# A change to a kernel

A Trainium2 kernel in Tile. Each change is traced through the code before it is run; then its result is given, and at the end why.

## The inputs

From the reference program:

~~~python
D_MODEL = 1024
BATCH = 1
SEQ = 1024
DEPTH = 2
RNN_WIDTH = 1024
RNN_BLOCKS = 16
RNN_CONV = 4
LRU_C = 8.0
NSA_HEADS = 16
NSA_KV_HEADS = 4
HEAD_DIM = 64
GQA_REP = NSA_HEADS // NSA_KV_HEADS
CMP_BLOCK = 32
CMP_STRIDE = 16
CMP_HIDDEN = 128
SLC_BLOCK = 64
SLC_TOPK = 4
WINDOW = 256
Q_CHUNK = 64
FORCE_BONUS = 1.0e4
ROPE_THETA = 500000.0
ROPE_DIM = HEAD_DIM // 4
SC_WIDTH = D_MODEL
SC_CONV = 3
D_FF = 2816
FFN_CONV = 3
EPS = 1e-6
NEG = -1e30
AB_SPLITS = (RNN_WIDTH, RNN_WIDTH, NSA_HEADS * HEAD_DIM) + (NSA_KV_HEADS * HEAD_DIM,) * 6 + (3 * NSA_HEADS,)
AB_IN = sum(AB_SPLITS)
AB_MIX = RNN_WIDTH + NSA_HEADS * HEAD_DIM
kernel_name = 'hybrid_rglru_nsa_shortconv_trunk'
~~~

The reference program's inputs, by name, type and shape:

~~~text
x: float32 [1, 1024, 1024]
c: float32 [1, 1024]
mod_w: float32 [2, 1024, 6144]
mod_b: float32 [2, 6144]
norm_mix_pre: float32 [2, 1024]
norm_mix_post: float32 [2, 1024]
norm_ffn_pre: float32 [2, 1024]
norm_ffn_post: float32 [2, 1024]
ab_w_in: float32 [1, 1024, 4656]
ab_conv_w: float32 [1, 4, 1024]
ab_conv_b: float32 [1, 1024]
lru_w_r: float32 [1, 16, 64, 64]
lru_b_r: float32 [1, 1024]
lru_w_i: float32 [1, 16, 64, 64]
lru_b_i: float32 [1, 1024]
lru_lam: float32 [1, 1024]
cmp_pe_k: float32 [1, 32, 64]
cmp_pe_v: float32 [1, 32, 64]
cmp_wk1: float32 [1, 2048, 128]
cmp_wk2: float32 [1, 128, 64]
cmp_wv1: float32 [1, 2048, 128]
cmp_wv2: float32 [1, 128, 64]
ab_w_out: float32 [1, 2048, 1024]
sc_w_in: float32 [1, 1024, 3072]
sc_conv_w: float32 [1, 3, 1024]
sc_conv_b: float32 [1, 1024]
sc_w_out: float32 [1, 1024, 1024]
ffn_w_gate: float32 [2, 1024, 2816]
ffn_w_up: float32 [2, 1024, 2816]
ffn_conv_w: float32 [2, 3, 2816]
ffn_conv_b: float32 [2, 2816]
ffn_w_down: float32 [2, 2816, 1024]
~~~

## The kernel

This version passes the check below. Parts that the changes do not touch are left out, as marked.

~~~python
import math
from contextlib import ExitStack
import itertools
import numpy as np
import concourse.bass as bass
import concourse.tile as tile
from concourse import mybir
from concourse._compat import with_exitstack
FT = mybir.dt.float32
FR = mybir.dt.float32r
BF = mybir.dt.bfloat16
AF = mybir.ActivationFunctionType
OP = mybir.AluOpType
# ... lines 14 to 17 left out
D = 1024
# ... lines 19 to 22 left out
FF = 2816
NF = FF // 128
# ... lines 25 to 28 left out
EPS = 1e-6
# ... lines 30 to 44 left out
def _unit_order():
# ... lines 46 to 48 left out
    for k in range(8):
        order += [("modk", k, h) for h in range(2)]
        order += [("ab", j) for j, after in zip((24, 25, 36), (1, 2, 3)) if after == k]
    later = mod(0, 2, 4, 3)
    ab = [("ab", 28), ("ab", 29), ("k1", 0), ("k1", 1)]
    ab += [("ab", j) for j in (26, 27, 32)] + [("v1", 0), ("v1", 1)]
    ab += [("ab", j) for j in (33, 16, 17, 18, 19, 20, 21, 22, 23, 34, 35)]
    ab += [("ab", 0), ("ab", 8)]
    for j in range(7):
        ab += [("ab", j + 1), ("lru", j), ("ab", 9 + j)]
    ab += [("lru", 7), ("ab", 30), ("ab", 31)]
    for n, u in enumerate(ab):
        order.append(u)
        if u[0] == "ab" and later and n > 0:
            order.append(later.pop(0))
# ... lines 64 to 66 left out
    def out(kind, n):
        for th in range(2):
            order.extend(kind + (dh, fp) for dh in range(2) for fp in range(n // 2))
    def ffn(i, mods):
        for f in range(NF):
            order.extend([("fg", i, f), ("fu", i, f)])
            for _ in range(2 if f % 8 == 7 else 1):
                if mods and f > 0:
                    order.append(mods.pop(0))
        order.extend(mods)
        out(("fd", i), NF)
    ffn(0, mod(0, 5) + mod(1, 1, 0))
    mods = mod(1, 2, 4, 3)
    for c in range(4):
        for us in ((8 + 2 * c, 16 + 2 * c), (9 + 2 * c, 17 + 2 * c), (2 * c, 2 * c + 1)):
            order.extend(("sc", u) for u in us)
            if c > 0 or us[0] > 8:
                order.extend(mods.pop(0) for _ in range(2))
# ... lines 85 to 89 left out
UNIT_AT = {u: i for i, u in enumerate(dict.fromkeys(UNITS))}
GATES = ("ab", 36)
# ... lines 92 to 96 left out
class K:
# ... lines 98 to 102 left out
    def pool(self, name, bufs=1, **kw):
        return self.tc.tile_pool(name=name, bufs=bufs, reuse_waits="tile", **kw)
# ... lines 105 to 107 left out
    def pool_sub(self, out, a, b):
        self.nc.gpsimd.tensor_tensor(out, a, b, op=OP.subtract)
# ... lines 110 to 127 left out
    def w_pump(self, ahead):
        upto = min(len(UNITS), self.w_next + ahead)
        while True:
            moved = False
            while self.w_dma_n < len(UNITS) and self.w_room():
# ... lines 133 to 142 left out
            while self.w_split_n < upto and self.w_split_n < self.w_dma_n:
# ... lines 144 to 153 left out
                st = self.w_st.pop(i)
                if UNITS[i] == GATES:
                    h3, s3 = (x.rearrange("p (k n) -> p k n", n=128) for x in (hi, st))
                    self.nc.scalar.copy(h3[:, :, :64], s3[:, :, :64])
                    self.pool_sub(h3[:, :, 64:], s3[:, :, :64], h3[:, :, :64].bitcast(FT))
# ... lines 159 to 163 left out
                self.nc.scalar.copy(hi, st)
                for c in (slice(0, 512), slice(512, 1024)):
                    self.pool_sub(lo[:, c], st[:, c], hi[:, c].bitcast(FT))
# ... lines 167 to 182 left out
    def w_free(self, i, pump=0):
        if _is_raw(UNITS[i]):
            self.w_done.add(i)
            self.w_st.pop(i)
        else:
            self.w_hl.pop(i)
# ... lines 189 to 191 left out
    def mod_unit(self, i, v, k):
# ... lines 193 to 200 left out
        if k == 7:
            macc = self.macc
            def columns():
                m = self.psbig().rearrange("p a (b n) -> p (a b) n", n=128)
# ... lines 205 to 209 left out
            self.mod_due.append(columns)
    def mods_here(self, limit=99):
        n = 0
        while n < limit and self.w_next < len(UNITS) and _is_mod(UNITS[self.w_next]):
            self.mod_unit(*UNITS[self.w_next][1:])
            n += 1
            if n % 8 == 5 and self.mod_due:
                self.mod_due.pop()()
        if self.mod_due:
            self.mod_due.pop()()
    def mod_col(self, gain, i, v):
        c = self.p_sm.tile([128, 8], FT, name="rowc", bufs=2)
        self.nc.vector.scalar_tensor_tensor(c, self.modc[:, i, v * 8:v * 8 + 8], 1.0, self.col(gain, 0, 8), op0=OP.add, op1=OP.mult)
        return c
    def row(self, out, gain, i, v):
        nc = self.nc
        c = self.mod_col(gain, i, v)
        for h in range(2):
            ps = self.ps1()
            for k in range(4):
                nc.tensor.transpose(ps[:, k * 128:(k + 1) * 128], c[:, 4 * h + k:4 * h + k + 1].to_broadcast([128, 128]), self.ident)
            nc.scalar.copy(out[:, h * 512:(h + 1) * 512], ps)
    def rstd(self, x, junk):
        nc = self.nc
        v = self.p_sm.tile([128, 1], FT, name="rs_v", bufs=8)
        nc.scalar.activation(junk, x, AF.Square, accum_out=v)
        nc.vector.tensor_scalar(v, v, 1.0 / D, EPS, op0=OP.mult, op1=OP.add)
        r = self.p_sm.tile([128, 1], FT, name="rs_r", bufs=8)
        nc.gpsimd.tensor_tensor(r, v, self.mhalf, op=OP.pow)
        return r
    def bnd1(self, tt, rowG, src, dst, x, last=False):
        nc = self.nc
        s = slice(tt * 128, (tt + 1) * 128)
        nc.sync.dma_start(x, src[s, :])
        y = self.y[tt]
        r = self.rstd(y, self.junk())
        nc.vector.tensor_tensor(y, y, rowG, op=OP.mult)
        nc.vector.scalar_tensor_tensor(x, y, r, x, op0=OP.mult, op1=OP.add)
        nc.sync.dma_start(dst[s, :], x)
        if not last:
            r = self.rstd(x, self.junk())
            nc.scalar.activation(y, x, AF.Copy, scale=r)
    def proj(self, w, ps, m=128, halves=(0, 1)):
        hi, lo = w
# ... lines 254 to 260 left out
    def split(self, hi, lo, x, eng="pool", act=True):
        if act:
            self.nc.scalar.copy(hi, x)
        else:
            self.nc.vector.tensor_copy(hi, x)
        if eng == "pool":
            self.pool_sub(lo, x, hi.bitcast(FT))
        else:
            self.nc.vector.tensor_tensor(lo, x, hi.bitcast(FT), op=OP.subtract)
    def y_tile(self, n, name="y"):
        return self.p_y.tile([128, 1024], FT, name=name, tag=f"y{n}")
    def run(self):
        nc, tc, ctx, aps = self.nc, self.tc, self.ctx, self.aps
        self.p_c = ctx.enter_context(tc.tile_pool(name="const", bufs=1))
        self.p_sm = ctx.enter_context(tc.tile_pool(name="small", bufs=2))
# ... lines 276 to 283 left out
        self.mhalf = self.p_c.tile([128, 1], FT, name="mhalf")
        nc.vector.memset(self.mhalf, -0.5)
# ... lines 286 to 288 left out
        self.d_x = [self.p_d.tile([T, D], FT, name=f"d_x{i}") for i in range(3)]
# ... lines 290 to 294 left out
        self.d_act = [self.p_d.tile([n, 128, T], FT, name=f"d_act{i}") for i, n in enumerate((NF, 8, NF))]
# ... lines 296 to 309 left out
    def mixer_ab_in(self, es, es_kv):
# ... lines 311 to 317 left out
        self.psbig = lambda: p_ps.tile([128, 2, 512], FT, name="mm")
        self.ps1 = lambda: p_ps.tile([128, 2, 512], FT, name="mm")[:, 0, :]
# ... lines 320 to 325 left out
        with self.pool("wkA0") as p:
            xs = []
            xt = p.tile([128, 8, T], FT, name="xt")
            self.new_macc = lambda v: self.p_sm.tile([128, D], FT, name="macc", bufs=1)
            self.p_w0, self.n0 = p, 2
            for tt in range(NT):
                xs.append(p.tile([128, D], FT, name="xs", bufs=8))
# ... lines 333 to 339 left out
            xps = [self.psbig() for _ in range(3)]
            mps = self.psbig()
# ... lines 342 to 344 left out
            opened, ks, mas, wait = {}, [], {}, []
            def x_tile(tt):
                x = xs[tt]
                r = self.rstd(x, h_lo[:, tt, :])
# ... lines 349 to 355 left out
                nc.scalar.copy(xt[:, :, tt * 128:(tt + 1) * 128], psf)
            def mod_k(k, h, ui, w):
# ... lines 358 to 379 left out
                wait.append(k)
            def h_k(k):
                sc, sh = A[:, k:k + 1], self.modc[:, 0, k:k + 1]
                hf = p.tile([128, D], FT, name="xs", bufs=8)
                nc.scalar.activation(h_hi[:, k, :], xt[:, k, :], AF.Identity, scale=sc, bias=sh)
                nc.scalar.activation(hf, xt[:, k, :], AF.Identity, scale=sc, bias=sh)
                for s in (slice(0, 512), slice(512, 1024)):
                    self.pool_sub(h_lo[:, k, s], hf[:, s], h_hi[:, k, s].bitcast(FT))
                ks.append(k)
                for want in opened:
                    part(want, k)
            def part(want, k):
# ... lines 392 to 396 left out
                for n, (st, mv, m) in enumerate(parts):
# ... lines 398 to 400 left out
            def next_unit():
# ... lines 402 to 405 left out
                else:
                    opened[u] = (ui, w, self.psbig())
                    for k in ks:
# ... lines 409 to 411 left out
            while UNITS[self.w_next][0] == "modk" or len(opened) < 3:
                while len(wait) > 1:
                    h_k(wait.pop(0))
                next_unit()
            while wait:
                h_k(wait.pop(0))
# ... lines 418 to 421 left out
        nc.scalar.activation(spt[:, 1], spt[:, 0], AF.Exp, scale=-1.0)
# ... lines 423 to 445 left out
        def later(n, f):
            due.append((self.tick + n, next(seq), f))
# ... lines 448 to 454 left out
        def unit(want, m=128):
            ui, w = self.w_get(want)
            ps = self.psbig()
# ... lines 458 to 460 left out
        def step():
# ... lines 462 to 480 left out
        def kc_unit(b, t):
            if t == 0:
                kcs[b] = []
                for e in range(2):
                    x = kcp.tile([128, NG, KCW], FR, name=f"kc{e}")
                    nc.vector.tensor_copy(x[:, :, T - 1:], z[:, None, :KCW - T + 1].to_broadcast([128, NG, KCW - T + 1]))
                    kcs[b].append(x)
            hi, lo = kcs[b]
            if b == 0:
                ui, _, ps = opened[("ab", 24 + t)]
                self.w_free(ui)
            else:
                ps = unit(("ab", 26 + t))
            for s in range(2):
                for o in range(2):
                    src = flat(ps)[64 * s:64 * s + 64, o:]
                    r = slice(64 * o, 64 * o + 64)
                    g = 2 * t + s
                    nc.scalar.copy(hi[r, g, :T - o], src)
                    nc.vector.tensor_tensor(lo[r, g, :T - o], src, hi[r, g, :T - o].bitcast(FT), op=OP.subtract)
            step()
        def compress(b):
            kc = kcs[b]
            us = [self.w_get(("k1" if b == 0 else "v1", i)) for i in range(2)]
            ps = self.psbig()
# ... lines 506 to 528 left out
            def second():
                ps = self.psbig()
                if b == 0:
                    hi, lo = w2["wk2"]
                    o = ps[:, 0, :256]
                    for n, (st, m) in enumerate(((hi, gh), (hi, gl_), (lo, gh))):
                        nc.tensor.matmul(o, st, m, start=(n == 0), stop=(n == 2))
                    o = o.rearrange("p (g n) -> p g n", g=NG)
                    for s in range(2):
                        r = slice(64 * s, 64 * s + 64)
                        nc.scalar.copy(bdk[0][r, :, r], o[r])
                        nc.vector.tensor_tensor(bdk[1][r, :, r], o[r], bdk[0][r, :, r].bitcast(FT), op=OP.subtract)
                else:
                    hi, lo = w2["wv2"]
                    for g in range(NG):
                        sl = slice(g * 64, g * 64 + 64)
                        for n, (st, m) in enumerate(((gh, hi), (gh, lo), (gl_, hi))):
                            nc.tensor.matmul(ps[:64, 0, sl], st[:, sl], m, start=(n == 0), stop=(n == 2))
                    o = ps[:64, 0, :256].rearrange("p (g n) -> p g n", g=NG)
                    for r in (slice(0, 64), slice(64, 128)):
                        nc.scalar.copy(vcmp[r, :, 0], o)
                        nc.vector.tensor_tensor(vcmp[r, :, 1], o, vcmp[r, :, 0].bitcast(FT), op=OP.subtract)
            return second
        def k_unit(b, t):
            ps = unit(("ab", (28 if b == 0 else 32) + t))
            hi, lo = big("t1", FR), big("t2", FR)
            nc.scalar.copy(hi, flat(ps))
            nc.vector.tensor_tensor(lo, flat(ps), hi.bitcast(FT), op=OP.subtract)
            for e, x in enumerate((hi, lo)):
                for s in range(2):
                    nc.sync.dma_start(self.d_k[b, 2 * t + s, e], x[64 * s:64 * s + 64].bitcast(FT))
            step()
# ... lines 561 to 563 left out
        ui, _, ps = opened[GATES]
        self.w_free(ui)
        gl, g2 = big("t4"), big("t6")
        nc.scalar.copy(g2[:64], flat(ps)[64:])
        nc.vector.tensor_tensor(gl[:64], flat(ps)[:64], g2[:64], op=OP.add)
        nc.scalar.activation(gl[:64], gl[:64], AF.Sigmoid)
        def gates_t():
            ps = self.psbig()
            for tt in range(NT):
                nc.tensor.transpose(ps[:, 0, tt * 64:(tt + 1) * 64], gl[:64, tt * 128:(tt + 1) * 128], self.ident[:64, :64])
            nc.scalar.copy(gates, ps[:, 0, :].rearrange("p (t c) -> p t c", c=64)[:, :, :48])
        later(3, gates_t)
        step()
# ... lines 577 to 591 left out
        def rope(rows, n):
            xs = []
            for x in range(2):
                a = rp.tile([128, T], FT, name=f"ra{x}")
                b = rp.tile([128, T], FT, name="ru")
                nc.sync.dma_start(a[:n], rows(x, 0))
                nc.sync.dma_start(b[:n], rows(x, 1))
                self.pool_add(a[:n], a[:n], b[:n])
                xs.append(a)
            c, s = cs[:n, 0], cs[:n, 1]
            for x in range(2):
# ... lines 603 to 606 left out
                nc.vector.tensor_tensor(t[:n], t[:n], u[:n], op=OP.subtract if x == 0 else OP.add)
# ... lines 608 to 610 left out
                nc.sync.dma_start(rows(x, 0), hi[:n].bitcast(FT))
                nc.sync.dma_start(rows(x, 1), lo[:n].bitcast(FT))
# ... lines 613 to 616 left out
        def q_cmp(j, qh, ql):
            g = j // 2
            ps = self.psbig()
# ... lines 620 to 625 left out
            nc.scalar.copy(sT, flat(ps))
            def trans():
                ps = self.psbig()
# ... lines 629 to 639 left out
                nc.vector.tensor_tensor(s3, s3, mx[:, :, None].to_broadcast([128, 16, NCMP]), op=OP.subtract)
# ... lines 641 to 656 left out
                dst = self.d_pg[g, :, :, 2 * (j % 2):2 * (j % 2) + 2, :].rearrange("t p s n -> p t (s n)")
                nc.sync.dma_start(dst, pg.rearrange("p (t n) -> p t n", t=NT))
# ... lines 659 to 685 left out
        for j in range(8):
            ps = unit(("ab", 16 + j))
            hi, lo = big("t1", FR), big("t2", FR)
            nc.scalar.activation(hi, flat(ps), AF.Copy, scale=0.125)
            nc.vector.scalar_tensor_tensor(lo, flat(ps), 0.125, hi.bitcast(FT), op0=OP.mult, op1=OP.subtract)
            for b, x in enumerate((hi, lo)):
# ... lines 692 to 694 left out
            step()
        def flush():
            while due:
# ... lines 698 to 700 left out
        def v_unit(b, t, vt, mk_vx):
            ps = unit(("ab", (30 if b == 0 else 34) + t))
            nc.scalar.copy(vt, flat(ps))
            def v_t():
                ps = self.psbig()
# ... lines 706 to 708 left out
                src = psf.rearrange("p t (g d) -> p g t d", g=2)
                for gg in range(2):
                    vx = mk_vx().rearrange("p (t e d) -> p t e d", t=NT, e=2)
                    nc.scalar.copy(vx[:, :, 0, :], src[:, gg])
                    nc.vector.tensor_tensor(vx[:, :, 1, :], src[:, gg], vx[:, :, 0, :].bitcast(FT), op=OP.subtract)
                    nc.sync.dma_start(self.d_v[b, 2 * t + gg], vx.rearrange("p t e d -> p (t e d)").bitcast(FT))
            later(2-b, v_t)
            step()
# ... lines 717 to 725 left out
        def conv(j):
            ps = unit(("ab", j))
# ... lines 728 to 730 left out
            nc.scalar.activation(xc, X, AF.Identity, scale=cw(3), bias=self.col("ab_cb", j))
# ... lines 732 to 735 left out
            step()
            return xc, xh, xl
        def gate(j):
            ps = unit(("ab", 8 + j))
            gg = big("t4")
            nc.scalar.activation(gg, flat(ps), AF.Gelu_apprx_tanh)
            step()
            return gg
        def rnn(j, xc, xh, xl, gg):
# ... lines 745 to 749 left out
            for e, bias in enumerate(("b_r", "b_i")):
                ps = self.psbig()
                w = slice(128 * e, 128 * e + 128)
                for n, (st, mv) in enumerate(((bh, xh), (bh, xl), (bl, xh))):
# ... lines 754 to 757 left out
                gt.append(t)
            r, i = gt
            th = big("t7")
            nc.scalar.activation(th, r, AF.Tanh, scale=sp8[:, 1, j:j + 1])
            a = r
            nc.scalar.activation(a, r, AF.Exp, scale=sp8[:, 0, j:j + 1])
            w = big("t8")
            nc.scalar.activation(w, a, AF.Square)
# ... lines 766 to 775 left out
        nxt = conv(0), gate(0)
        for j in range(7):
            (x, gg), x1 = nxt, conv(j + 1)
            rnn(j, *x, gg)
            nxt = x1, gate(j + 1)
        rnn(7, *nxt[0], nxt[1])
# ... lines 782 to 793 left out
    def load_k(self, g):
        ks = []
        for b in range(2):
# ... lines 797 to 799 left out
            ks.append(t.bitcast(FR))
        self.KV[g] = [ks, None]
    def load_v(self, g):
        vs = []
        for b in range(2):
            t = self.p_kv.tile([128, NT, 2, HD], FT, name=f"v{b}", bufs=1)
            self.nc.sync.dma_start(t.rearrange("p t e d -> p (t e d)"), self.d_v[b, g])
            vs.append(t.bitcast(FR))
# ... lines 808 to 816 left out
    def attention(self, es):
# ... lines 818 to 824 left out
        self.junk = lambda: p2.tile([128, D], BF, name="junk")
        mk_pb = lambda: p2.tile([128, 1024], FT, name="pb", bufs=4)
# ... lines 827 to 829 left out
        for f in (mk_pb, self.junk, mk_ol, mk_of, mk_oc):
            f()
        p2.tile([128, 512], FT, name="dummy", bufs=1)
        self.ps1 = lambda: p_dn.tile([128, 512], FT, name="dn")
# ... lines 834 to 837 left out
        def y_half(tt, h, ps):
# ... lines 839 to 841 left out
            else:
                nc.scalar.copy(y, ps)
                self.y_has.add((tt, h))
        def down_half(tt, h, ws, ah, al, s):
            ps = p_dn.tile([128, 512], FT, name="dn")
            n, last = 0, 3 * len(ws) - 1
            for f, (hi, lo) in enumerate(ws):
# ... lines 849 to 858 left out
        def filler(c, ws):
            tts = [qt for _, qt in self.order[8 * c:8 * c + 8]]
            rn_load(c, tts[0])
            for n, tt in enumerate(tts):
                if n < 7:
                    rn_load(c, tts[n + 1])
                t = rn.pop((c, tt))
                for h in range(2):
                    yield lambda h=h, t=t, tt=tt: down_half(tt, h, ws, t[:, :, 0, :], t[:, :, 1, :], slice(0, 128))
        def score_steps(st):
# ... lines 869 to 874 left out
            ks = KV[g][0]
# ... lines 876 to 878 left out
            for hp in range(2):
                mx = p.tile([128, 2, 4], FT, name="mx", bufs=3)
                sm = p.tile([128, 2, 2], FT, name="sm", bufs=3)
                for hh in range(2):
                    h = 2 * hp + hh
                    P = mk_pb() if qt >= 4 else p.tile([128, 512], FT, name="ps", bufs=4)
                    W = p.tile([128, 384], FT, name="pw", bufs=8)
                    st["P"].append(P)
                    st["W"].append(W)
                    def scores(h=h, hh=hh, P=P, W=W, mx=mx, sm=sm):
                        prev = -3e38
                        for c0 in range(0, nk, 512):
                            n = min(512, nk - c0)
                            ps = p_s.tile([128, 512], FT, name="s")
                            for e in range(2):
                                nc.tensor.matmul(ps[:, :n], q[:, h, :], ks[0][:, e, c0:c0 + n], start=(e == 0), stop=(e == 1))
                            acc = mx[:, hh, c0 // 512:c0 // 512 + 1]
                            nc.vector.tensor_tensor_reduce(out=P[:, c0:c0 + n], in0=ps[:, :n], in1=bt[:, c0:c0 + n], scale=1.0,
                                                           scalar=prev, op0=OP.add, op1=OP.max, accum_out=acc)
                            prev = acc
                        ps = p_s.tile([128, 512], FT, name="s")
                        for e in range(2):
                            nc.tensor.matmul(ps[:, :nw], q[:, h, :], ks[1][:, e, w0:nk], start=(e == 0), stop=(e == 1))
                        accw = mx[:, hh, 2:3]
                        nc.vector.tensor_tensor_reduce(out=W[:, :nw], in0=ps[:, :nw], in1=win[:, 384 - nw:], scale=1.0,
                                                       scalar=-3e38, op0=OP.add, op1=OP.max, accum_out=accw)
# ... lines 905 to 907 left out
                        nc.scalar.activation(P[:, :nk], P[:, :nk], AF.Exp, bias=mx[:, hh, li:li + 1], accum_out=sm[:, hh, 0:1])
                        nc.scalar.activation(W[:, :nw], W[:, :nw], AF.Exp, bias=accw, accum_out=sm[:, hh, 1:2])
                    yield scores
                def norm(hp=hp, sm=sm):
                    nc.vector.reciprocal(sm, sm)
                    nc.vector.tensor_tensor(sm, sm, gates[:, qt, 4 * g + 2 * hp:4 * g + 2 * hp + 2, 1:3], op=OP.mult)
                    for hh in range(2):
                        P, W = st["P"][2 * hp + hh], st["W"][2 * hp + hh]
# ... lines 916 to 918 left out
        def pv_steps(st):
# ... lines 920 to 923 left out
            tiles = {}
            O = p_o.tile([128, 4, 128], FT, name="o")
            last = len(items) - 1
            def tr(n):
# ... lines 928 to 930 left out
                for h in range(4):
                    if kind == "c":
                        src = pg[:, h, :]
                    elif kind == "s":
                        src = st["P"][h][:, k * 128:(k + 1) * 128]
                    else:
                        src = st["W"][h][:, k * 128 - w0:k * 128 - w0 + 128]
                    nc.tensor.transpose(ps[:m, h, :], src, self.ident)
                hi = p2.tile([128, 4, 128], FR, name="pth", bufs=3)
                nc.scalar.copy(hi[:m], ps[:m])
                if kind == "c":
                    nc.vector.tensor_tensor(hi[m:], ps[:m], hi[:m].bitcast(FT), op=OP.subtract)
                    tiles[n] = (hi, None)
                else:
                    lo = p2.tile([128, 4, 128], FR, name="ptl", bufs=3)
                    nc.vector.tensor_tensor(lo, ps, hi.bitcast(FT), op=OP.subtract)
                    tiles[n] = (hi, lo)
            def pv(n):
                kind, k = items[n]
                hi, lo = tiles.pop(n)
# ... lines 951 to 954 left out
                if lo is not None:
# ... lines 956 to 965 left out
            nc.scalar.copy(ol, O[64:])
# ... lines 967 to 970 left out
            nc.scalar.copy(oc[:, 0], of)
            nc.vector.tensor_tensor(oc[:, 1], of, oc[:, 0].bitcast(FT), op=OP.subtract)
# ... lines 973 to 983 left out
        for _ in score_steps_run(score_steps(cur)):
            pass
        for n, (g, qt) in enumerate(units):
# ... lines 987 to 991 left out
            nxt = None
            sc = iter(())
            if n + 1 < len(units):
                if units[n + 1][0] != g:
                    load_k(g + 1)
                nxt = unit_load(*units[n + 1])
                sc = score_steps(nxt)
# ... lines 999 to 1005 left out
            for _ in pvs:
                k += 1
                while done_s < ns and done_s * npv <= k * ns:
# ... lines 1009 to 1012 left out
                while done_f < nf and (done_f + 1) * npv <= (k + 1) * nf:
# ... lines 1014 to 1021 left out
            for h in range(2):
                down_half(qt, h, ws, oc[:, 0], oc[:, 1], slice(0, 128))
            if g == NG - 1:
                if n % 8 == 0:
                    rowG = self.p_sm.tile([128, D], FT, name="macc", bufs=1)
                    self.row(rowG, "mix_post0", 0, 2)
                    bx = self.p_kv.tile([128, 2, T], FT, name="k0", bufs=2)
                if nxt:
                    self.bnd1(qt, rowG, aps["x"], self.d_x[0], bx[:, n % 2, :])
                else:
                    self.last = (qt, rowG)
            cur = nxt
        for x in wsr[NG - 1] + wsa[NG - 1]:
            self.w_free(x[0])
    def rest(self, es):
# ... lines 1037 to 1041 left out
        self.psbig = lambda: p_ps.tile([128, 2, 512], FT, name="mm")
        self.ps1 = lambda: p_ps.tile([128, 512], FT, name="one", bufs=6)
        self.junk = lambda: p_j.tile([128, D], BF, name="junk")
        half = lambda h: slice(512 * h, 512 * h + 512)
# ... lines 1046 to 1048 left out
        def wsplit(src):
            hi, lo = p_x.tile([128, 512], FR, name="xh", bufs=10), p_x.tile([128, 512], FR, name="xl", bufs=10)
            nc.scalar.copy(hi, src)
            self.pool_sub(lo, src, hi.bitcast(FT))
            return hi, lo
        def pair_jobs(u1, u2, plain):
            self.mods_here()
            i1, s1 = self.w_get(u1)
            a11, a12 = s1[:, half(0)], s1[:, half(1)]
# ... lines 1058 to 1061 left out
            a21, a22 = s2[:, half(0)], s2[:, half(1)]
# ... lines 1063 to 1073 left out
            S1, S2, S3, S4 = S12[:, half(0)], S12[:, half(1)], S34[:, half(0)], S34[:, half(1)]
# ... lines 1075 to 1078 left out
            tt(S2, S1, a11, op=OP.subtract)
            yield
            wt[u1, "S2"] = wsplit(S2)
            tt(S3, a11, a21, op=OP.subtract)
            yield
            wt[u1, "S1"] = wsplit(S1)
            tt(S4, a12, S2, op=OP.subtract)
# ... lines 1086 to 1094 left out
        def out_jobs(u, th):
            self.mods_here()
            i, s = self.w_get(u)
            fp = u[-1]
            wt[u, 2 * fp] = wsplit(s[:, half(0)])
            yield
            wt[u, 2 * fp + 1] = wsplit(s[:, half(1)])
            self.w_free(i, 2)
            yield
        def phases():
            fg = lambda i: [(("fg", i, f), ("fu", i, f)) for f in range(NF)]
            sc = [p for c in range(4) for p in ((8 + 2 * c, 16 + 2 * c), (9 + 2 * c, 17 + 2 * c), (2 * c, 2 * c + 1))]
            out = lambda kind, n: [kind + (dh, fp) for _ in range(2) for dh in range(2) for fp in range(n // 2)]
            return [fg(0), out(("fd", 0), NF), [(("sc", a), ("sc", b)) for a, b in sc], out(("sco",), 8), fg(1), out(("fd", 1), NF)]
        def all_jobs():
            for n, us in enumerate(phases()):
                for m, u in enumerate(us):
                    for _ in (out_jobs(u, 0) if n % 2 else pair_jobs(*u, m < 2)):
# ... lines 1113 to 1115 left out
        def jobs_upto(n):
            while done[0] < n and next(jobs, None) is not None:
                done[0] += 1
        def job_count(n):
            return sum(2 * len(us) if m % 2 else 7 * len(us) - 6 for m, us in enumerate(phases()[:n]))
        BLK = {"B11": (0, 1), "B21": (2, 3), "B22": (4, 5), "T1": (6, 7), "T2": (8, 9), "T3": (11, 12), "T4": (13, 10)}
        hb = {}
        def new_blocks(names):
            for b in names:
                hb[b] = [slot(n, b).rearrange("p a (b n) -> p (a b) n", n=512) for n in BLK[b]]
        def temp(n, name):
            return slot(n, name, FT).rearrange("p a (b n) -> p (a b) n", n=512)
        def bsplit(b, k, x, dve=False):
            hi, lo = hb[b][0][:, k, :], hb[b][1][:, k, :]
            nc.scalar.copy(hi, x)
            if dve:
                nc.vector.tensor_tensor(lo, x, hi.bitcast(FT), op=OP.subtract)
            else:
                self.pool_sub(lo, x, hi.bitcast(FT))
        def trans(ps, th, k):
            for q in range(4):
                nc.tensor.transpose(ps[:, q * 128:(q + 1) * 128], self.y[4 * th + q][:, k * 128:(k + 1) * 128], self.ident)
        def affine(out, ps, AB, k):
            nc.vector.tensor_scalar(out, ps, AB[0][:, k:k + 1], AB[1][:, k:k + 1], op0=OP.mult, op1=OP.add)
        h1 = []
        def keep_first():
            h1[:] = [temp(12, "h11"), temp(13, "h21")]
        def h_first(th, AB, keep, ks=range(8)):
            for k in ks:
                if k % 4 == 0:
                    new_blocks(("B11", "B21")[k // 4:k // 4 + 1])
                    if keep and k == 0:
                        keep_first()
                ps = self.ps1()
                trans(ps, th, k)
                hf = h1[k // 4][:, k % 4, :] if keep else p_x.tile([128, 512], FT, name="hf", tag="xl" if k % 2 else "xh", bufs=10)
                affine(hf, ps, AB, k)
                bsplit(("B11", "B21")[k // 4], k % 4, hf, k % 2 == 0)
        def h_again(k):
            if k == 0:
                keep_first()
            hi, lo = (x[:, k % 4, :].bitcast(FT) for x in hb[("B11", "B21")[k // 4]])
            nc.vector.tensor_tensor(h1[k // 4][:, k % 4, :], hi, lo, op=OP.add)
        class Second:
            def __init__(s, th, AB):
                s.th, s.AB = th, AB
                new_blocks(("B22", "T1"))
                s.x12, s.x22, s.t1, s.b21, s.t4 = temp(10, "h12"), temp(11, "h22"), *h1, []
# ... lines 1164 to 1170 stand in the diff
                affine(x22, pb, s.AB, k + 4)
                bsplit("B22", k, x22)
                nc.scalar.activation(x12, pa, AF.Identity, scale=s.AB[0][:, k:k + 1], bias=s.AB[1][:, k:k + 1])
                s.sub(t1, x12, t1)
                bsplit("T1", k, t1, k % 2 == 1)
            def two(s, k):
                x12, x22, t1, b21 = (x[:, k, :] for x in (s.x12, s.x22, s.t1, s.b21))
                if k == 0:
                    new_blocks(("T2",))
                s.sub(x12, x22, x12)
                s.sub(x22, x22, t1)
                bsplit("T2", k, x22)
                s.t4.append(p_x.tile([128, 512], FT, name="t4", tag="xl" if k % 2 else "xh", bufs=10))
                s.sub(s.t4[k], b21, x22)
            def three(s, n):
                if n % 2 == 0:
                    new_blocks(("T4" if n else "T3",))
                for k in (2 * (n % 2), 2 * (n % 2) + 1):
                    if n < 2:
                        bsplit("T3", k, s.x12[:, k, :])
                    else:
                        bsplit("T4", k, s.t4[k])
        class Pair:
            def __init__(s, u, n, ts, post):
                s.u, s.n, s.ts, s.post = u, n, ts, post
                s.steps = iter((s.p1, s.e1, s.p2, s.e2, s.p6, s.e6, s.p5, s.e5, s.p7, s.e7, s.p3, s.e3, s.p4, lambda: None))
                s.left = 7
            def step(s):
                next(s.steps)()
                next(s.steps)()
                s.left -= 1
            def tiles(s, nU):
                s.G, U = self.y_tile(4 + s.n % 2, "G"), self.y_tile(6 + s.n % 2, "U")
# ... lines 1204 to 1225 stand in the diff
            def prod(s, ps, w, b, start, again=False):
                wh, wl = (x.rearrange("p (k n) -> p k n", n=128) for x in (wt.get if again else wt.pop)((s.u[0], w)))
                bh, bl = hb[b]
                n = 0
                for k in range(4):
                    for st, mv in ((wh, bh), (wh, bl), (wl, bh)):
                        nc.tensor.matmul(ps, st[:, k, :], mv[:, k, :], start=start and n == 0, stop=n == 11, skip_group_check=True)
                        n += 1
            def p1(s):
                s.a = self.ps1()
                s.prod(s.a, "A11", "B11", True)
            def e1(s):
                s.U, = s.tiles(1)
                nc.scalar.copy(s.G1, s.a)
            def p2(s):
                s.c = self.ps1()
                s.prod(s.c, "A12", "B21", True)
            def e2(s):
                nc.vector.tensor_tensor(s.G1, s.c, s.G1, op=OP.add)
            def p6(s):
                s.prod(s.a, "S2", "T2", False)
            def e6(s):
                nc.scalar.copy(s.G2, s.a)
            def p5(s):
                s.c = self.ps1()
                s.prod(s.c, "S1", "T1", True)
                s.post.g1(s)
            def e5(s):
                nc.scalar.copy(s.U, s.c)
            def p7(s):
                s.prod(s.a, "S3", "T3", False)
            def e7(s):
                nc.vector.tensor_tensor(s.U, s.a, s.U, op=OP.add)
            def p3(s):
                s.prod(s.c, "S4", "B22", False)
            def e3(s):
                nc.vector.tensor_tensor(s.G2, s.c, s.G2, op=OP.add)
            def p4(s):
                s.prod(s.a, "A22", "T4", False)
                s.post.g2(s)
        def up_phase(ph, ts, post, AB, extra):
            us = phases()[ph]
            base = job_count(ph)
            end = job_count(ph + 1)
            ps = [Pair(u, n, ts, post) for n, u in enumerate(us)]
            p0, p1 = ps[:2]
            jobs_upto(base + 4)
            for n in range(4):
# ... lines 1274 to 1287 stand in the diff
                jobs_upto(base + 9 + n)
            p0.sec_end()
            for n in range(4):
                p1.sec(n)
                h.three(n)
                jobs_upto(base + 13 + n)
            p1.sec_end()
            at = base + 8
            for n, p in enumerate(ps):
                if n < 2:
                    continue
                while p.left:
                    jobs_upto(min(at + 10, end + 8))
                    p.step()
                    at += 1
                    if n == len(ps) - 1:
                        extra(7 - p.left)
                post.end(p)
        acts = {}
        def act_load(d, n, th, fp):
            at = fp if th == 0 else 4 + (fp + 7) % 10 if n == NF else 4 + fp
            if at < 14 and fp < 10 or th == 0:
                t = slot(at, "act")
                hi, lo = t[:, 0, :], t[:, 1, :]
            else:
                hi, lo = (self.p_y.tile([128, 1024], FR, name="act", tag=f"y{6 + e}") for e in range(2))
# ... lines 1314 to 1320 stand in the diff
            r = half(h)
            nc.scalar.activation(acc[:, r], G[:, r], AF.Identity, scale=cw(2), bias=cb)
            for s in (1, 2):
                a, b = max(r.start, s), r.stop
                nc.vector.scalar_tensor_tensor(acc[:, a:b], G[:, a - s:b - s], cw(2 - s), acc[:, a:b], op0=OP.mult, op1=OP.add)
        class PostFfn:
            def __init__(s, i, d):
                s.i, s.d = i, d
            def conv(s, p, h):
                if not hasattr(p, "acc"):
                    p.acc = self.y_tile(p.n % 2, "acc")
                conv(p.acc, p.G, h, lambda k: self.col(f"ffn_cw{s.i}", k * NF + p.n), self.col(f"ffn_cb{s.i}", p.n))
            def g1(s, p):
                if p.ts[0] == 0:
                    s.conv(p, 0)
            def g2(s, p):
                if p.ts[0]:
                    s.conv(p, 0)
                s.conv(p, 1)
            def end(s, p):
                for h, u in ((p.ts[1], p.U), (p.ts[0], p.a)):
                    x = p.acc[:, half(h)]
                    nc.scalar.activation(x, x, AF.Silu)
                    nc.vector.tensor_tensor(x, x, u, op=OP.mult)
                nc.sync.dma_start(s.d[p.n], p.acc)
        class PostSc:
            def __init__(s, d):
                s.d, s.accs = d, {}
            def g1(s, p):
                pass
            def g2(s, p):
                pass
            def end(s, p):
                c, e = divmod(p.n, 3)
                tt = nc.vector.tensor_tensor
                if e < 2:
                    j = 2 * c + e
                    tt(p.G2, p.G2, p.U, op=OP.mult)
                    tt(p.G1, p.G1, p.a, op=OP.mult)
                    acc = s.accs[j] = self.y_tile(e, "acc")
                    for h in range(2):
                        conv(acc, p.G, h, lambda k: self.col("sc_cw", k * 8 + j), self.col("sc_cb", j))
                    return
                a, b = s.accs.pop(2 * c), s.accs.pop(2 * c + 1)
                b1, b2 = (b[:, half(h)] for h in p.ts)
                tt(b2, b2, p.U, op=OP.mult)
                tt(b1, b1, p.a, op=OP.mult)
                for h in range(2):
                    tt(a[:, half(h)], a[:, half(h)], p.G[:, half(h)], op=OP.mult)
                nc.sync.dma_start(s.d[2 * c], a)
                nc.sync.dma_start(s.d[2 * c + 1], b)
        def out_phase(ph, d, n, norm, src, dst, nxt):
            us = phases()[ph]
            base = job_count(ph)
            end = job_count(ph + 1)
            loads = iter([(th, fp) for th in range(2) for fp in range(n // 2)])
            at = 0
            def load_upto(th, fp):
                while (th, fp) not in loaded:
                    x = next(loads)
                    if x not in loaded:
                        act_load(d, n, *x)
                        loaded.add(x)
            self.mods_here()
            rowG = self.p_sm.tile([128, D], FT, name="macc", bufs=1)
# ... lines 1386 to 1404 stand in the diff
                    tail = 4 if (th, dh) == (1, 1) else 0
                    ws = {}
                    for f in range(n):
                        for a in range(6):
                            if (th, f + a) < (1, n):
                                x = (th, (f + a) // 2) if f + a < n else (th + 1, (f + a - n) // 2)
                                if x[0] < 2 and (dh == 1 or x[0] == th):
                                    load_upto(*x)
                        jobs_upto(min(base + at + 8, end + (4 if nxt else 0)))
                        u = us[at // 2]
                        ws[f] = wt.pop((u, f))
                        at += 1
                        if f < n - tail:
# ... lines 1418 to 1430 stand in the diff
                        keep(ps, th, dh, q)
# ... lines 1432 to 1440 stand in the diff
        def mods_of(i, gain, v_sc, v_sh):
            return self.mod_col(gain, i, v_sc), self.modc[:, i, v_sh * 8:v_sh * 8 + 8]
# ... lines 1443 to 1449 stand in the diff
        AB = mods_of(0, "ffn_pre0", 4, 3)
        h_first(1, AB, True, range(2))
        self.bnd1(*self.last, aps["x"], self.d_x[0], slot(6, "x", FT)[:, 0, :])
        jobs_upto(4)
        h_first(1, AB, True, range(2, 8))
        up_phase(0, (1, 0), PostFfn(0, self.d_act[0]), AB, acts_ahead(self.d_act[0], NF))
        AB = out_phase(1, self.d_act[0], NF, ("ffn_post0", 0, 5), self.d_x[0], self.d_x[1], (1, "mix_pre1", 1, 0))
        up_phase(2, (0, 1), PostSc(self.d_act[1]), AB, acts_ahead(self.d_act[1], 8))
        AB = out_phase(3, self.d_act[1], 8, ("mix_post1", 1, 2), self.d_x[1], self.d_x[2], (1, "ffn_pre1", 4, 3))
        up_phase(4, (0, 1), PostFfn(1, self.d_act[2]), AB, acts_ahead(self.d_act[2], NF))
        out_phase(5, self.d_act[2], NF, ("ffn_post1", 1, 5), self.d_x[2], aps["out"], None)
def score_steps_run(it):
    for f in it:
        f()
        yield
@with_exitstack
def trunk_kernel(ctx, tc, aps, stop_after=None, dbg=None):
    K(ctx, tc, aps, stop_after, dbg).run()
def _cols_of(v):
    v = np.asarray(v, np.float32)
    return v.reshape(-1, 128).T
def host_arrays(inp):
    f = lambda k: np.asarray(inp[k], np.float32)
    cols = np.zeros((128, NCOL), np.float32)
    def put(name, a):
        o, n = COL[name]
        cols[:, o:o + n] = a
    put("c", _cols_of(f("c")[0]))
    for i in range(2):
        put(f"mod_b{i}", _cols_of(f("mod_b")[i]))
        for a, b in (("mix_pre", "norm_mix_pre"), ("mix_post", "norm_mix_post"),
                     ("ffn_pre", "norm_ffn_pre"), ("ffn_post", "norm_ffn_post")):
            put(f"{a}{i}", _cols_of(f(b)[i]))
        put(f"ffn_cw{i}", np.concatenate([_cols_of(f("ffn_conv_w")[i, k]) for k in range(3)], 1))
        put(f"ffn_cb{i}", _cols_of(f("ffn_conv_b")[i]))
    put("ab_cw", np.concatenate([_cols_of(f("ab_conv_w")[0, k]) for k in range(4)], 1))
    put("ab_cb", _cols_of(f("ab_conv_b")[0]))
    put("b_r", _cols_of(f("lru_b_r")[0]))
    put("b_i", _cols_of(f("lru_b_i")[0]))
    put("lam", _cols_of(f("lru_lam")[0]))
    put("pe_k", _cols_of(f("cmp_pe_k")[0]))
    put("pe_v", _cols_of(f("cmp_pe_v")[0]))
    put("sc_cw", np.concatenate([_cols_of(f("sc_conv_w")[0, k]) for k in range(3)], 1))
    put("sc_cb", _cols_of(f("sc_conv_b")[0]))
# ... lines 1494 to 1512 left out
    for s in range(2):
        r = slice(64 * s, 64 * s + 64)
        lru[:, r, 64 * s:64 * s + 64] = wr[s::2]
        lru[:, r, 128 + 64 * s:192 + 64 * s] = wi[s::2]
    ab = f("ab_w_in")[0]
    ab = np.concatenate([ab, np.zeros((D, 4736 - ab.shape[1]), np.float32)], 1)
    srcs = {"ab": ab, "sc": f("sc_w_in")[0]}
    rows = f("ab_w_out")[0]
# ... lines 1521 to 1524 left out
    for u, i in UNIT_AT.items():
# ... lines 1526 to 1530 left out
        elif u[0] == "abo":
            wu[i] = rows[u[1] * 128:(u[1] + 1) * 128]
        elif u[0] in ("fd", "sco"):
            w = fd[u[1]] if u[0] == "fd" else f("sc_w_out")[0]
            dh, fp = u[-2:]
            w = w[fp * 256:(fp + 1) * 256, dh * 512:(dh + 1) * 512]
# ... lines 1537 to 1547 left out
def kernel(**inputs):
# ... lines 1549 to 1556 left out
    aps["out"] = nc.dram_tensor("out_0_dram", (T, D), FT, kind="ExternalOutput").ap()
# ... lines 1558 to 1560 left out
    return r.results[0]["out_0_dram"].reshape(1, T, D)
~~~

## The check

Each version is built for the chip and then run in the instruction-level simulator with its race detector on. The run must end, and the outputs must be finite and agree with the reference within bounds. A version can fail by a data race, a semaphore race, a deadlock, NaN or inf, wrong values, a read of memory that it has not written, or a refusal by the build. The simulator fills memory that was never written with NaN and refuses most reads of bytes that still belong to an earlier tile. Tile gives a tile its slot at its first write; tiles of one tag take their slots in the order in which the code first writes them, while other ready work may be reordered; a deadlock over slots is found when the kernel is built. The race detector takes semaphore waits and drains, with what follows from them, as order. Queue order serves between TensorE's matmuls and transposes, except in the row-tile case below; on another engine it does not order a compute instruction's write after an earlier compute instruction's read, whatever the distance. It also counts as data races, when nothing orders them, two engines on one PSUM bank and 32-partition quadrant, reads included; two matmuls from different row tiles of one tiling mode into one bank and quadrant; and two Pool instructions in which different Q7 cores both read or both write the same 16 partitions, the cores being counted from each operand's start partition. A wait on an engine's compute instruction covers its earlier compute instructions. Most reads of SBUF or PSUM bytes last written under another tensor's name are refused, padding included.

## Change 1, to the kernel above

~~~diff
--- before.py
+++ after.py
@@ -1164,7 +1164,8 @@
             def sub(s, o, a, b):
                 nc.vector.tensor_tensor(o, a, b, op=OP.subtract)
             def one(s, k):
-                pa, pb = self.ps1(), self.ps1()
+                ps = self.psbig()
+                pa, pb = ps[:, 0, :], ps[:, 1, :]
                 trans(pb, s.th, k + 4)
                 trans(pa, s.th, k)
                 x12, x22, t1 = s.x12[:, k, :], s.x22[:, k, :], s.t1[:, k, :]
@@ -1204,22 +1205,23 @@
                 s.G1, s.G2 = (s.G[:, half(h)] for h in s.ts)
                 return [U[:, half(h)] for h in range(nU)]
             def pre(s, n):
-                if n == 0:
-                    s.U1, s.U2 = s.tiles(2)
-                    s.a, s.b = self.ps1(), self.ps1()
                 w, b = (("A11", "B11"), ("A21", "B11"), ("A12", "B21"), ("A22", "B21"))[n]
-                ps, o = ((s.a, s.G2), (s.b, s.U2), (s.a, s.G1), (s.b, s.U1))[n]
-                s.prod(ps, w, b, n < 2, True)
-                nc.scalar.copy(o, ps)
+                ps = self.ps1()
+                s.prod(ps, w, b, True, True)
+                if n < 2:
+                    s.ab = getattr(s, "ab", []) + [ps]
+                    return
+                if n == 2:
+                    s.U1, = s.tiles(1)
+                o = (s.G1, s.U1)[n - 2]
+                nc.scalar.copy(o, s.ab[n - 2])
+                nc.vector.tensor_tensor(o, ps, o, op=OP.add)
             def sec(s, n):
-                if n == 0:
-                    s.a, s.b = self.ps1(), self.ps1()
                 w, b = (("A12", "B22"), ("A22", "B22"), ("A11", "T1"), ("A21", "T1"))[n]
-                s.prod((s.a, s.b)[n % 2], w, b, n < 2)
+                s.prod(s.ab[n % 2], w, b, False)
             def sec_end(s):
-                nc.vector.tensor_tensor(s.G2, s.a, s.G2, op=OP.add)
-                nc.vector.tensor_tensor(s.U2, s.b, s.U2, op=OP.add)
-                s.a, s.U = s.U1, s.U2
+                nc.scalar.copy(s.G2, s.ab[0])
+                s.a, s.U = s.U1, s.ab[1]
                 s.post.g1(s)
                 s.post.g2(s)
                 s.post.end(s)
@@ -1274,14 +1276,9 @@
                 p0.pre(n)
                 jobs_upto(base + 5 + n)
             h = Second(ts[1], AB)
-            p1.pre(0)
-            h.one(0)
-            p1.pre(1)
-            h.one(1)
-            h.one(2)
-            p1.pre(2)
-            h.one(3)
-            p1.pre(3)
+            for n in range(4):
+                h.one(n)
+                p1.pre(n)
             for n in range(4):
                 p0.sec(n)
                 h.two(n)
@@ -1314,7 +1311,10 @@
             v = lambda x: x.rearrange("p (f t) -> p f t", f=2)
             nc.sync.dma_start(v(lo.bitcast(FT)), d[2 * fp:2 * fp + 2, :, half(th)].rearrange("f p t -> p f t"))
             nc.scalar.copy(hi, lo.bitcast(FT))
-            self.pool_sub(lo, lo.bitcast(FT), hi.bitcast(FT))
+            if th == 0 and fp > 3:
+                nc.vector.tensor_tensor(lo, lo.bitcast(FT), hi.bitcast(FT), op=OP.subtract)
+            else:
+                self.pool_sub(lo, lo.bitcast(FT), hi.bitcast(FT))
             for e in range(2):
                 acts[th, 2 * fp + e] = (v(hi)[:, e, :], v(lo)[:, e, :])
         def conv(acc, G, h, cw, cb):
@@ -1386,19 +1386,34 @@
             self.row(rowG, *norm)
             AB = mods_of(*nxt) if nxt else None
             self.y = [None] * NT
-            between = []
+            between = {}
             def mm(ps, th, dh, f, q, w):
                 for k, (st, mv) in enumerate(((0, 0), (0, 1), (1, 0))):
                     nc.tensor.matmul(ps[q], acts[th, f][st][:, q * 128:(q + 1) * 128], w[mv],
                                      start=f == 0 and k == 0, stop=f == n - 1 and k == 2, skip_group_check=True)
+            ss = {}
             def keep(ps, th, dh, q):
                 tt = 4 * th + q
                 if dh == 0:
                     self.y[tt] = self.y_tile(q)
-                nc.scalar.copy(self.y[tt][:, half(dh)], ps[q])
+                    ss[tt] = self.p_sm.tile([128, 2], FT, name="ss", bufs=8)
+                nc.scalar.activation(self.junk()[:, :512], ps[q], AF.Square, accum_out=ss[tt][:, dh:dh + 1])
+                nc.vector.tensor_tensor(self.y[tt][:, half(dh)], ps[q], rowG[:, half(dh)], op=OP.mult)
+                if dh == 0:
+                    nc.vector.tensor_scalar(ss[tt][:, 0:1], ss[tt][:, 0:1], 1.0 / D, EPS, op0=OP.mult, op1=OP.add)
             def norms(tt):
                 x = self.y_tile(4 + tt % 2, "x") if tt < 4 else slot(9 + 2 * (tt % 2), "x", FT)[:, 0, :]
-                self.bnd1(tt, rowG, src, dst, x, nxt is None)
+                rows = slice(tt * 128, (tt + 1) * 128)
+                nc.sync.dma_start(x, src[rows, :])
+                v, y = ss.pop(tt), self.y[tt]
+                nc.vector.scalar_tensor_tensor(v[:, 0:1], v[:, 1:2], 1.0 / D, v[:, 0:1], op0=OP.mult, op1=OP.add)
+                r = self.p_sm.tile([128, 1], FT, name="rs_r", bufs=8)
+                nc.gpsimd.tensor_tensor(r, v[:, 0:1], self.mhalf, op=OP.pow)
+                nc.vector.scalar_tensor_tensor(x, y, r, x, op0=OP.mult, op1=OP.add)
+                nc.sync.dma_start(dst[rows, :], x)
+                if nxt:
+                    r = self.rstd(x, self.junk())
+                    nc.scalar.activation(y, x, AF.Copy, scale=r)
             for th in range(2):
                 for dh in range(2):
                     ps = [self.ps1() for _ in range(4)]
@@ -1418,13 +1433,11 @@
                             for q in range(4):
                                 mm(ps, th, dh, f, q, ws[f])
                             ws.pop(f)
-                        for _ in range(1 if n == NF else 2):
-                            if between and th == 1:
-                                between.pop(0)()
+                        if th == 1:
+                            for g in between.pop(f, ()):
+                                g()
                         if nxt and n == NF and (th, dh) == (1, 1) and 8 <= f < 16:
                             h_again(f - 8)
-                    while between:
-                        between.pop(0)()
                     for q in range(4):
                         for f in sorted(ws):
                             mm(ps, th, dh, f, q, ws[f])
@@ -1432,9 +1445,12 @@
                         if dh == 1 and th == 1:
                             norms(4 + q)
                     if (th, dh) == (0, 1):
-                        between += [lambda: None] + [lambda tt=tt: norms(tt) for tt in range(4)]
+                        at_norm, at_h = ((1, 2, 3, 4), range(7, 15)) if n == NF else ((0, 0, 1, 1), (3, 3, 4, 4, 5, 5, 6, 6))
+                        for i, f in enumerate(at_norm):
+                            between.setdefault(f, []).append(lambda i=i: norms(i))
                         if nxt:
-                            between += [lambda k=k: h_first(0, AB, n < NF, ks=(k,)) for k in range(8)]
+                            for k, f in enumerate(at_h):
+                                between.setdefault(f, []).append(lambda k=k: h_first(0, AB, n < NF, ks=(k,)))
             acts.clear()
             loaded.clear()
             return AB
@@ -1443,7 +1459,7 @@
         loaded = set()
         def acts_ahead(d, n):
             def extra(step):
-                for fp in {2: (0, 1), 4: (2,)}.get(step, ()):
+                for fp in {1: (0, 1), 2: (2, 3) if n == NF else (2,)}.get(step, ()):
                     act_load(d, n, 0, fp)
                     loaded.add((0, fp))
             return extra
~~~

### Trace

1. Hunks in order.
 - `one`: two `ps1()` tiles become the two banks of one `psbig()` ("mm").
 - `pre`/`sec`/`sec_end`: the first two products stay in PSUM as `s.ab`; later products accumulate on them; `s.U` becomes a PSUM tile; only one half of U is taken.
 - `up_phase`: `h.one(n)` and `p1.pre(n)` alternate.
 - `act_load`: the subtract moves to VectorE for th 0, fp > 3.
 - `keep`/`norms`: a Square sum per half goes to a new tag "ss"; the gain multiply reads PSUM directly; `bnd1` is inlined.
 - `between`: a list becomes a dict keyed by f.
 - `acts_ahead`: loads come at steps 1 and 2, and slot 3 is added for NF.

2. PSUM space and slots. "one" has `bufs=6`, one bank each, and "mm" takes two banks. In a space of 8 banks, "mm" has one slot. `one(k)` writes `pb` in bank 1 and `pa` in bank 0 by transposes, then VectorE reads `pb` and ScalarE reads `pa`: different banks. The next `psbig()` waits for both reads, which need no later tile. `columns` also takes "mm", but its reads follow at once. No cycle.

3. Live "one" tiles. p0.pre(0), (1): 2 live. pre(2), pre(3): one temporary each, freed by the VectorE add. p1.pre repeats this: at most 2 + 2 + 2 = 6, and the p0 temporaries can already go. `sec` opens none. p0.sec_end reads p0's two and `post.end` finishes them; pair 2 then needs `s.a` and `s.c`. Their releases depend only on earlier code. Closed.

4. Is the algebra kept? For p0, ab[0] = A11·B11 and ab[1] = A21·B11. pre(2): `nc.scalar.copy(o, s.ab[0])` into G1, then A12·B21 is added. pre(3): U1 = ab[1] + A22·B21. sec(0): ab[0] += A12·B22; sec(1): ab[1] += A22·B22; sec(2), sec(3): += A11·T1, A21·T1. The old G2 was A11·B11 + (A12·B22 + A11·T1): the same sum. U2 likewise.

5. Do the accumulate bits survive? `prod(ps, w, b, True, True)` has `start` only at `prod`'s own n == 0, once in each pre. The Trainium skill's PSUM page says a first_mm clears its own bank, and engine reads leave bits alone. Temporaries and transposes lie in other banks, so `start=False` in sec adds. The read by ScalarE in pre(2) precedes the sec write of that bank; Tile records this write after read.

6. Does every user accept PSUM in `s.U`? PostFfn.end: `nc.vector.tensor_tensor(x, x, u, op=OP.mult)` has one PSUM input. PostSc n = 0 and 1 give e = 0 and 1: `tt(p.G2, p.G2, p.U)`, again one PSUM input. `p.a` is U1 in SBUF. The limit of one PSUM tensor input holds. U's second half is never written; is it read? Only `U[:, half(0)]` is returned. G1 is written at pre(2) and G2 at sec_end, before `post.g1`. Closed.

7. Weight keys. pre uses `wt.get` and sec pops A12, A22, A11, A21 once each. The jobs up to base+8 precede p1.pre as before. Moving `h.one(0)` ahead of `p1.pre(0)` touches B22, T1 and temps 10 to 12, none of which p1.pre reads; it reads B11 and B21.

8. y tags. `tiles` is now first called at pre(2): G on y4/y5, U on y6/y7. Second reads `self.y[4*th+q]` on y0 to y3, and acc on y0 is written only in sec_end, after all `one` calls. Earlier holders of y4 to y7 have their last reads before. Closed.

9. `act_load` subtract on VectorE: in place, same start partition, SBUF operands, FR output as elsewhere. `lo` is written only after `hi` has been copied from it, which Tile orders.

10. `acts_ahead` slots. After the first step `7 - p.left` is 1; p1 of the last pair has read B11 (slots 0, 1). Loads of fp 0, 1 go there. Step 2 runs p2, the last read of B21 (slots 2, 3); fp 2, 3 go there. Is the DRAM data written? For NF, fp 3 is d[6], d[7], stored by pairs 6, 7 of 22. For n = 8, fp 2 is d[4], d[5], stored at pair 8, before pair 11; fp 3 needs pair 11's end and is excluded. Later `load_upto` skips pairs in `loaded`. Closed.

11. `keep`: ScalarE Square and VectorE multiply both read ps[q] with no data dependence between them. Is this a bank collision? Tile serializes any same-bank pair of two engines within a tensor, and `v_t` of the passing code already has ScalarE copying gg = 1 beside VectorE reading gg = 0 of one tile. Closed by Tile's bank tracking.

12. Norm values. dh 0: v0 = s0/D + EPS. norms: v0 = s1/D + v0, then power -0.5. y already has the gain, and `x = y*r + x` matches gain times normalized y. Columns 0 and 1 are both written by accum_out before being read. "ss" has 8 slots for at most 8 tt; growth is tiny. `junk()[:, :512]` is never read.

13. rowG on "macc", one slot. It is written before the loops; its last read is keep(1, 1, 3), earlier than the old norms(7). Pending mods are flushed by `self.mods_here()` before it. No new cycle.

14. `between`, NF: norms at f 1 to 4, h at 7 to 14, all below 22, inside th 1, dh 0. n = 8: norms at 0, 0, 1, 1; h at 3 to 6, below 8. All of it thus runs before keep(1, 0, q) takes y0 to y3 again. With nxt None only the norms are set. h_first's slots 0 to 3 held th 0 activations, whose matmuls are all earlier. `h_again` runs at dh 1, after h 7. Its temps 12 and 13 held fp 1, 2 of th 1, read by f 5 < 8.

15. xh/xl. In out phases 8 weight tiles are ahead and one `hf` is taken among 10 slots; one weight has just been popped. PSUM there: 4 accumulators plus one for h_first, within 6.

16. Forecast. The riskiest new access is the unordered pair of reads of `ps[q]` in `keep`, closed by Tile's same-bank serialization; next is the continued accumulation into `s.ab`, closed by `start=False` on a private bank. Nothing found fails, so a pass is expected.

Verdict before the run: it passes the check (chance of passing: 85 in 100).

### Result

The version passed the check. It also gave the right result on a Trainium2 chip.

## Why change 1 passed

A near version produced NaN or inf:

~~~text
NonfiniteError: d_act1_84 has 131072 nan elements, 100%
~~~

From that version to this one:

~~~diff
--- before.py
+++ after.py
@@ -1460,5 +1460,5 @@
         def acts_ahead(d, n):
             def extra(step):
-                for fp in {1: (0, 1), 2: (2, 3)}.get(step, ()):
+                for fp in {1: (0, 1), 2: (2, 3) if n == NF else (2,)}.get(step, ()):
                     act_load(d, n, 0, fp)
                     loaded.add((0, fp))
~~~

The version that passed could most easily have broken at the early loads of the next phase. `extra(7 - p.left)` runs inside the last pair, before `post.end(p)`. In `PostSc.end` the stores `s.d[2 * c]` and `s.d[2 * c + 1]` come only when `e` is 2. Blocks 4 and 5 are therefore stored at pair 8, and blocks 6 and 7 at pair 11, the last one. `act_load` with fp 3 reads `d[2 * fp:2 * fp + 2]`, which is blocks 6 and 7. `(2, 3) if n == NF else (2,)` keeps that load out of the phase with 8 blocks. In the FFN phases pairs 6 and 7 of 22 have stored these blocks long before.

The near version differs only in loading fp 3 there too. Its message names `d_act1`, the tensor with 8 blocks, and 131072 NaN elements at 100%. One such load covers 2 x 128 x 512 = 131072 elements, all unwritten. The rule is the task's statement, confirmed by the message, that the simulator fills unwritten memory with NaN. Tile can order a read after a store issued earlier in the code; here the store stood later. The near version on a chip: not run.

The trace in hindsight. Step 10 decided it: "fp 3 needs pair 11's end and is excluded" is exactly the fault of the near version, and its block numbers recount correctly. Step 2's single slot for "mm" rests on left-out lines that open the pool. Steps 2 and 3 feared a slot cycle; the build and the run settle that. Step 11's two readers of one bank and step 5's continued accumulation are settled for the checker by its pass, and the chip run gave right values.

To carry over. When a change moves a DRAM load earlier in a phase, find for each block the pair whose end stores it, separately for each producer, and check that this store is issued before the load.
